# Two-layer trunk with FFN, mLSTM, gated linear attention and LRU branches

A Trainium2 kernel in raw Bass, and a series of changes to it. Each change is traced through the code, then its result is given.

The kernel keeps 544 token columns on chip, 512 of a prompt and 4 for each of 8 sample sequences, and runs two layers over them. Weight blocks are loaded into `stage`, split by the scalar engine into a high part `wh` and by the vector engine into a low part `wl`, and multiplied in three passes into the two `pair` buffers of PSUM. The four banks of `Q` hold what each head needs besides: scores, transposes, state updates, sample outputs, column sums. The engines are ordered by hand with counting semaphores whose thresholds are computed from the layer `L` and the head `i`. Within one engine, `Chain.link` makes an instruction complete before the next one is issued.

## The inputs

The reference program's inputs, by name, type and shape:

~~~text
x_prompt: float32 [1, 512, 1024]
x_sample: float32 [8, 4, 1024]
state_mlstm_C: float32 [2, 8, 4, 256, 128]
state_mlstm_n: float32 [2, 8, 4, 128]
state_mlstm_m: float32 [2, 8, 4]
state_gla_S: float32 [2, 8, 4, 128, 256]
state_lru_h: float32 [2, 8, 1024]
state_lru_conv: float32 [2, 8, 3, 1024]
norm_ffn1: float32 [2, 1024]
w_ffn1_in: float32 [2, 1024, 5632]
w_ffn1_out: float32 [2, 2816, 1024]
norm_mix: float32 [2, 1024]
w_in: float32 [2, 1024, 11288]
b_ml_if: float32 [2, 8]
g_ml_norm: float32 [2, 1024]
w_gla_lr2: float32 [2, 16, 512]
b_gla_gate: float32 [2, 512]
g_gla_norm: float32 [2, 1024]
w_conv: float32 [2, 4, 1024]
b_conv: float32 [2, 1024]
w_lru_a: float32 [2, 8, 128, 128]
b_lru_a: float32 [2, 1024]
w_lru_i: float32 [2, 8, 128, 128]
b_lru_i: float32 [2, 1024]
lru_lambda: float32 [2, 1024]
w_out: float32 [2, 1024, 1024]
norm_ffn2: float32 [2, 1024]
w_ffn2_in: float32 [2, 1024, 5632]
w_ffn2_out: float32 [2, 2816, 1024]
norm_final: float32 [1024]
~~~

## The kernel

This version passes the check below. Parts that the changes do not touch are left out, as marked.

~~~python
from contextlib import ExitStack
import concourse.bass as bass
from concourse import mybir
F32 = mybir.dt.float32
F32R = mybir.dt.float32r
I32 = mybir.dt.int32
ALU = mybir.AluOpType
ACT = mybir.ActivationFunctionType
ds = bass.ds
P = 128
D = 1024
KT = D // P
DEPTH = 2
T = 512
SEQS, TS = 8, 4
NS = SEQS * TS
N = T + NS
HALF = N // 2
FF = 2816
HEADS = 4
DK = 128
DV = D // HEADS
C = 128
NC = T // C
EPS = 1e-6
NEG = -1e30
LEVELS = [64, 32, 16, 8, 4, 2, 1]
NL = len(LEVELS)
SM = DV + P
NLS = 2
FF_HALVES = [12, 10]
assert sum(FF_HALVES) * P == FF
W_SLOT = 2048
FFN_BLOCKS = sum(FF_HALVES) + 2 * KT
FFN_TILES = 2 * sum(FF_HALVES) + 2 * KT
HEAD_BLOCKS, HEAD_TILES = 4, 8
LRU_BLOCKS, LRU_TILES = 3, 6
MIX_BLOCKS = 2 * HEADS * HEAD_BLOCKS + KT // 2 * LRU_BLOCKS
GATE_TILES = 2
MIX_TILES = GATE_TILES + 2 * HEADS * HEAD_TILES + KT // 2 * LRU_TILES
OUT_BLOCKS, OUT_TILES = KT // 2, KT
BLK_MIX = FFN_BLOCKS
BLK_OUT = BLK_MIX + MIX_BLOCKS
BLK_FFN2 = BLK_OUT + OUT_BLOCKS
LAYER_BLOCKS = BLK_FFN2 + FFN_BLOCKS
TILE_MIX = FFN_TILES
TILE_OUT = TILE_MIX + MIX_TILES
TILE_FFN2 = TILE_OUT + OUT_TILES
LAYER_TILES = TILE_FFN2 + FFN_TILES
V_MIX, V_FFN2, V_NEXT, V_GML, V_GGLA = 0, 8, 16, 24, 32
V_CONV, V_BCONV, V_BA, V_BI, V_LAM, V_BGLA = 40, 72, 80, 88, 96, 104
V_COLS = 108
V_FIRST = DEPTH * V_COLS
V_ALL = V_FIRST + KT
GATE_W = KT * P
STORES = 2 + HEADS * 3 + HEADS * 2 + 4
def spread(ap, dim, n):
    shape = list(ap.shape)
    shape[dim] = n
    return ap.broadcast_to(shape)
class Chain:
    def __init__(self, eng, sem, ready):
        self.eng, self.sem, self.ready, self.n = eng, sem, ready, 0
        self.spare = eng.alloc_register(f"{sem.name}_spare")
        eng.reg_mov(self.spare, 1)
    def hold(self):
        self.eng.reg_alu(self.spare, self.spare, 1, ALU.max)
    def end(self):
        self.eng.wait_ge(self.ready, self.spare)
    def restart(self):
        self.hold()
        self.eng.sem_clear(self.sem)
        self.n = 0
    def link(self, ins):
        self.n += 1
        ins.then_inc(self.sem, 1)
        self.eng.wait_ge(self.sem, self.n)
CONST_LOADS = 9
def trunk(nc, x_T, w_up1, w_down1, w_mix, w_gates, w_o, w_up2, w_down2, vec, b_if, w_lr2, w_ra, w_ri, consts, level_masks,
          m0, c0, n0, s0, h0, conv0, o_y, o_pc, o_pm, o_ps, o_ph, o_pconv,
          o_sc, o_sn, o_sm, o_ss, o_sh, o_sconv, rows_dram):
    with ExitStack() as ctx:
        def sb(name, shape, dt=F32, where=ctx):
            return where.enter_context(nc.sbuf_tensor(name, shape, dt))
        def sem(name):
            return ctx.enter_context(nc.semaphore(name))
# ... lines 87 to 93 left out
        V = sb("vectors", [P, V_ALL])
# ... lines 95 to 100 left out
        sq = sb("sq", [P, N])
        xg = sb("xg", [P, N])
        sd = sb("sd", [P, N])
        rstd = sb("rstd", [P, N])
# ... lines 105 to 138 left out
        CS = sb("CS", [P, SEQS, DV], where=heads)
# ... lines 140 to 145 left out
        cols = sb("cols", [P, 8], where=heads)
        lr2 = sb("lr2", [P, P], where=heads)
        heads.close()
        lru = ExitStack()
# ... lines 150 to 167 left out
        def psum(name, shape):
            return ctx.enter_context(nc.psum_tensor(name, shape, F32))
        pair = [psum("stream_a", [P, 2, 512]), psum("stream_b", [P, 2, 512])]
        Q = psum("mix", [P, 4, 512])
# ... lines 172 to 193 left out
        rows_stored = sem("rows_stored")
        root_done = sem("root_done")
        head_samples = sem("head_samples")
        heads_done = sem("heads_done")
        state_stored = sem("state_stored")
# ... lines 199 to 204 left out
        a_scores, a_kw, a_u, a_c = sem("a_scores"), sem("a_weights"), sem("a_update"), sem("a_state")
        a_den, a_out, a_h, a_us = sem("a_denominator"), sem("a_out"), sem("a_h"), sem("a_sample_update")
        a_mean, a_hc, a_sq, a_sqs = sem("a_mean"), sem("a_centred"), sem("a_squares"), sem("a_square_sum")
        a_var = sem("a_var")
        b_lr, b_cs = sem("b_lr_loaded"), sem("b_state_loaded")
        b_z, b_zin, b_ln, b_diff, b_exp = sem("b_z"), sem("b_z_in"), sem("b_ln"), sem("b_diff"), sem("b_exp")
        b_fac, b_ring, b_took = sem("b_factors"), sem("b_ring_full"), sem("b_ring_took")
        b_u, b_c, b_out, b_h = sem("b_update"), sem("b_state"), sem("b_out"), sem("b_h")
        b_us, b_sq, b_sqs, b_var = sem("b_sample_update"), sem("b_squares"), sem("b_square_sum"), sem("b_var")
        l_vec, l_w = sem("l_vectors_loaded"), sem("l_weights_loaded")
# ... lines 215 to 221 left out
        RB, SI, EM, Ex = seven[:, 0:4, :], seven[:, 4, :], seven[:, 5, :], seven[:, 6, :]
        glr = xg[64:80, :]
        kh, bc, eb = sq, acc, sd
        rr, aa = sd, (sq, xg)
        def halves(ap):
            return ap.rearrange("p (a b) -> p a b", a=2)
        def banks(p):
            return p[:, :, 0:HALF]
        block = ctx.enter_context(nc.Block())
        @block.sync
        def _(sp):
            sp.dma_start(V[:], vec).then_inc(vec_loaded, 16)
            def load(n, slot, src):
                sp.wait_ge(split_done, n + 1)
                width = src.shape[1]
                sp.dma_start(stage[:, slot, 0:width], src).then_inc(block_loaded[slot], 16)
# ... lines 238 to 269 left out
        def _(pool):
            pool.memset(eps_t[:], EPS)
            pool.memset(zero_t[:], 0.0)
            pool.memset(one_t[:], 1.0).then_inc(split_done, 2)
            pool.memset(rstdT[:], 1.0).then_inc(tile_done, 2)
            pool.memset(sdT[:], 1.0).then_inc(init_done, 1)
        @block.tensor
        def _(pe):
            def three_pass(out, lhs, rhs, first, last):
                (lh, ll), (rh, rl) = lhs, rhs
                for a, b, f, z in ((lh, rh, first, False), (ll, rh, False, False), (lh, rl, False, last)):
                    mm = [pe.matmul(out(h), a(h), b(h), start=f, stop=z) for h in range(2)]
                return mm[-1]
            def block_ready(n):
                pe.wait_ge(split_done, n + 3)
            def tile(t, slot, k_tiles, width, col, act=(xh, xl), weights=(wh, wl), late=None, fresh=None,
# ... lines 286 to 290 left out
                for k in ks:
# ... lines 292 to 295 left out
                    c0_ = k * width + col
                    mm = three_pass(lambda h: p[:, h, 0:HALF],
                                    [lambda h, w=w: w[:, c0_:c0_ + P] for w in weights],
                                    [lambda h, a=a: a[:, k, h * HALF:(h + 1) * HALF] for a in act],
                                    k == 0, k == k_tiles - 1)
                if ks[-1] == k_tiles - 1:
                    mm.then_inc(tile_done, count)
            def norm_squares():
                pe.wait_ge(const_loaded, 16 * CONST_LOADS)
                for h in range(2):
                    mm = pe.matmul(Q[:, h, 0:HALF], ones[:], acc[:, h * HALF:(h + 1) * HALF], start=True, stop=True)
                return mm
            def ffn_in_block(L, n, t, j, norm=None):
# ... lines 309 to 314 left out
            def ffn(L, first, first_tile, h_base, norm):
# ... lines 316 to 318 left out
                for half, tiles in enumerate(FF_HALVES):
# ... lines 320 to 328 left out
                    with pe.Fori(0, KT // 2) as i:
                        for j in range(2):
                            block_ready(i * 2 + (n + j))
                            tile(i * 2 + (t + j), j, tiles, P, 0, act=(hh, hl), weights=(wh[:, j], wl[:, j]),
                                 late=lambda left: pe.wait_ge(h_done, hd - left))
                    n, t = n + KT, t + KT
            def value_tiles(t, j):
                for which, starts in enumerate(([c * C for c in range(NC)], [N - C])):
                    pe.wait_ge(tile_free, t + which + 1)
                    for c, tok in enumerate(starts):
                        out = pair[which][:, c // 2, c % 2 * DV:(c % 2 + 1) * DV]
                        for k in range(KT):
                            for a, b, f, z in ((xh, wh, k == 0, False), (xl, wh, False, False),
                                               (xh, wl, False, k == KT - 1)):
                                mm = pe.matmul(out, a[:, k, tok:tok + C], b[:, j, k * DV:(k + 1) * DV],
                                               start=f, stop=z)
                    mm.then_inc(tile_done, 1)
            def pair_block(n, t, j, after_first=None, inside=((), ())):
                block_ready(n)
                for e in range(2):
                    done = 0
                    for k, between in inside[e]:
                        tile(t + e, e, KT, 2 * P, e * P, weights=(wh[:, j], wl[:, j]), ks=range(done, k))
                        between()
                        done = k
                    tile(t + e, e, KT, 2 * P, e * P, weights=(wh[:, j], wl[:, j]), ks=range(done, KT))
                    if after_first and e == 0:
                        after_first()
# ... lines 357 to 366 left out
            def sample_states(b_, v, out_col, lhs_of):
                for s_ in range(SEQS):
                    mm = pe.matmul(Q[:, b_, out_col + s_ * TS:out_col + (s_ + 1) * TS], lhs_of(s_, v),
                                   qs[:, T + s_ * TS:T + (s_ + 1) * TS], start=False, stop=s_ == SEQS - 1,
                                   skip_group_check=True)
                return mm
            def sample_updates(pair_, b_, done):
                for e in range(2):
                    mm = pe.matmul(Q[:, b_, e * DV:(e + 1) * DV], Kws[:, 2 * pair_ + e, :], val[0:NS, NC, 0:DV],
                                   start=True, stop=True)
                mm.then_inc(done, 1)
            def column_sum(src, b_, done):
                for h in range(2):
                    mm = pe.matmul(Q[:, b_ + h, 0:HALF], ones[:], src[:, h * HALF:(h + 1) * HALF], start=True, stop=True)
                mm.then_inc(done, 1)
            def mlstm_head(L, i):
                B = L * HEADS + i
                n = L * LAYER_BLOCKS + i * HEAD_BLOCKS + BLK_MIX
                t = L * LAYER_TILES + i * HEAD_TILES + (TILE_MIX + GATE_TILES)
                taken = L * (8 * HEADS) + i * 4 + 1
                pair_block(n, t, 0)
                block_ready(n + 1)
                value_tiles(t + 2, 1)
                pe.wait_ge(tile_free, t + 4)
                pe.wait_ge(root_done, L * (2 * HEADS) + i + 1)
                pe.wait_ge(head_samples, taken)
                for c in range(NC):
                    sl = slice(c * C, (c + 1) * C)
                    pe.matmul(Q[:, 0, sl], kT[:, sl], qT[:, sl], start=True, stop=True)
                for c in range(NC):
                    sl = slice(c * C, (c + 1) * C)
                    pe.transpose(Q[:, 1, sl], kT[:, sl], ident[:])
                sm = slice(T, N)
                pe.matmul(Q[0:NS, 2, 0:NS], kT[:, sm], qT[:, sm], start=True, stop=True)
                pe.transpose(Q[0:NS, 2, NS:NS + P], kT[:, sm], ident[:])
                pe.wait_ge(a_rows, B * 16 + 16)
                for c in range(NC + 1):
                    m = C if c < NC else NS
                    mm = pe.matmul(Q[0:m, 2, 200 + c:201 + c], RB[0:1, 3, c * C:c * C + m], ones[0:1, 0:1],
                                   start=True, stop=True)
                mm.then_inc(a_scores, 1)
                def updates():
                    pe.wait_ge(a_kw, B + 1)
                    for c in range(NC):
                        pe.matmul(Q[:, c, 0:DV + P], Kw[:, c, :], val[:, c, :], start=True, stop=True).then_inc(a_u, 1)
                def sample_out(v):
                    if v == 0:
                        pe.wait_ge(a_cs, B * 32 + 32)
                        pe.wait_ge(a_c, B * NC + NC)
                    pe.matmul(Q[:, 3, SM + v * NS:SM + (v + 1) * NS], val[0:NS, NC, v * P:(v + 1) * P],
                              wS[0:NS, sm], start=True, stop=False, skip_group_check=True)
                    if v < 2:
                        sample_states(3, v, SM + v * NS, lambda s_, v_: CS[:, s_, v_ * P:(v_ + 1) * P])
                pair_block(n + 2, t + 4, 0, updates,
                           ((), ((KT - 2, lambda: sample_out(0)),)))
                def over_chunks(v):
                    vs = slice(v * P, (v + 1) * P)
                    for c in range(NC):
                        sl = slice(c * C, (c + 1) * C)
                        mm = pe.matmul(Q[:, v, sl], val[:, c, vs], wS[:, sl], start=True, stop=c == 0)
                        if c:
                            mm = pe.matmul(Q[:, v, sl], Cst[:, c - 1, vs], qs[:, sl], start=False, stop=True)
                    return mm
                over_chunks(2)
                sample_out(1)
                sample_out(2)
                pe.matmul(Q[:, 3, SM + 2 * NS:SM + 3 * NS], ones[:], qn[:], start=False, stop=True,
                          skip_group_check=True)
                pe.matmul(Q[:, 3, SM + 3 * NS:SM + 3 * NS + SEQS], Kts[:], Ex[0:NS, T + TS - 1:N:TS],
                          start=True, stop=True).then_inc(a_den, 1)
                over_chunks(0)
                over_chunks(1).then_inc(a_out, 1)
                def mean():
                    pe.wait_ge(a_h, B + 1)
                    column_sum(wS, 0, a_mean)
                    sample_updates(0, 2, a_us)
                def third():
                    pe.wait_ge(head_samples, taken + 1)
                    sample_updates(2, 2, a_us)
                pair_block(n + 3, t + 6, 1, mean, ((), ((2, lambda: sample_updates(1, 3, a_us)), (6, third))))
                pe.wait_ge(a_sqs, B + 1)
                column_sum(hsq[:, 0], 0, a_var)
                pe.wait_ge(head_samples, taken + 2)
                sample_updates(3, 3, a_us)
            def gla_head(L, i):
                B = L * HEADS + i
                n = L * LAYER_BLOCKS + i * HEAD_BLOCKS + (BLK_MIX + HEADS * HEAD_BLOCKS)
                t = L * LAYER_TILES + i * HEAD_TILES + (TILE_MIX + GATE_TILES + HEADS * HEAD_TILES)
                def decays():
                    pe.wait_ge(b_lr, B * 16 + 16)
                    pe.wait_ge(root_done, L * (2 * HEADS) + HEADS + 1 + i)
                    for h in range(2):
                        mm = pe.matmul(Q[:, h, 0:HALF], lr2[64:80, :], xg[64:80, h * HALF:(h + 1) * HALF],
                                       start=True, stop=True)
                    mm.then_inc(b_z, 1)
                pair_block(n, t, 0, inside=(((3, decays),), ()))
                block_ready(n + 1)
                value_tiles(t + 2, 1)
                sm = slice(T, N)
                def ring(r):
                    if r >= 4:
                        pe.wait_ge(b_took, B * 10 + (r - 3))
                    return r % 4
                def scores():
                    pe.wait_ge(b_fac, B + 1)
                    for r in range(NL + 1):
                        q = ring(r)
                        for c in range(NC):
                            sl = slice(c * C, (c + 1) * C)
                            lhs, rhs = (kT[:, sl], qT[:, sl]) if r == 0 else (seven[:, r - 1, sl], seven[:, r - 1, sl])
                            mm = pe.matmul(Q[:, q, sl], lhs, rhs, start=True, stop=True)
                        mm.then_inc(b_ring, 1)
                    q = ring(NL + 1)
                    for c in range(NC):
                        sl = slice(c * C, (c + 1) * C)
                        mm = pe.transpose(Q[:, q, sl], kh[:, sl], ident[:])
                    mm.then_inc(b_ring, 1)
                    q = ring(NL + 2)
                    pe.transpose(Q[0:NS, q, P:2 * P], kh[:, sm], ident[:])
                    pe.matmul(Q[0:NS, q, 0:NS], kT[:, sm], qT[:, sm], start=True, stop=True)
                    for e in range(NLS):
                        lv = seven[:, NL - NLS + e, sm]
                        mm = pe.matmul(Q[0:NS, q, (e + 1) * NS:(e + 2) * NS], lv, lv, start=True, stop=True)
                    mm.then_inc(b_ring, 1)
                pair_block(n + 2, t + 4, 0, scores)
                pe.wait_ge(b_took, B * 10 + 10)
                for c in range(NC):
                    pe.matmul(Q[:, c, 0:DV], Kw[:, c, :], val[:, c, 0:DV], start=True, stop=True).then_inc(b_u, 1)
                def sample_out(v):
                    if v == 0:
                        pe.wait_ge(b_cs, B * 16 + 16)
                        pe.wait_ge(b_c, B * NC + NC)
                    pe.matmul(Q[:, 3, SM + v * NS:SM + (v + 1) * NS], val[0:NS, NC, v * P:(v + 1) * P],
                              wS[0:NS, sm], start=True, stop=False, skip_group_check=True)
                    sample_states(3, v, SM + v * NS, lambda s_, v_: CS[:, s_, v_ * P:(v_ + 1) * P])
                def outputs():
                    for v in range(2):
                        vs = slice(v * P, (v + 1) * P)
                        for c in range(NC):
                            sl = slice(c * C, (c + 1) * C)
                            mm = pe.matmul(Q[:, v, sl], val[:, c, vs], wS[:, sl], start=True, stop=c == 0)
                            if c:
                                mm = pe.matmul(Q[:, v, sl], Cst[:, c - 1, vs], qs[:, sl], start=False, stop=True)
                    mm.then_inc(b_out, 1)
                    sample_updates(0, 2, b_us)
                taken = L * (8 * HEADS) + i * 4 + (4 * HEADS + 1)
                def second():
                    pe.wait_ge(b_h, B + 1)
                    sample_updates(1, 3, b_us)
                def third():
                    pe.wait_ge(head_samples, taken + 1)
                    sample_updates(2, 2, b_us)
                pair_block(n + 3, t + 6, 1, outputs,
                           (((3, lambda: sample_out(0)), (6, lambda: sample_out(1))), ((4, second), (7, third))))
                pe.wait_ge(b_sqs, B + 1)
                column_sum(hsq[:, 0], 0, b_var)
                pe.wait_ge(head_samples, taken + 2)
                sample_updates(3, 3, b_us)
            def lru_pair(L, i, j2):
                pr = L * (KT // 2) + i * 2 + j2
                n = L * LAYER_BLOCKS + i * 6 + (BLK_MIX + 2 * HEADS * HEAD_BLOCKS + 3 * j2)
                t = L * LAYER_TILES + i * 12 + (TILE_MIX + GATE_TILES + 2 * HEADS * HEAD_TILES + 6 * j2)
                def gates(j):
                    if j2 == 0 and j == 0:
                        pe.wait_ge(l_w, L * 64 + i * 32 + 32)
                    pe.wait_ge(l_xc, pr * 2 + (j + 1))
                    pe.wait_ge(l_sig, pr * 2 + (j + 1))
                    for w_, b_ in ((wra, 0), (wri, 2)):
                        for h in range(2):
                            mm = pe.matmul(Q[:, b_ + h, 0:HALF], w_[:, 2 * j2 + j, :], xc[:, j, h * HALF:(h + 1) * HALF],
                                           start=True, stop=True)
                    mm.then_inc(l_ri, 1)
                s0_ = j2 % 2
                pair_block(n, t, s0_)
                pair_block(n + 1, t + 2, 1 - s0_, lambda: gates(0))
                gates(1)
                pair_block(n + 2, t + 4, s0_)
            with pe.Fori(0, DEPTH) as L:
                ffn(L, 0, 0, 0, L * (3 * KT) + KT)
# ... lines 546 to 553 left out
                with pe.Fori(0, OUT_BLOCKS // 2) as i:
                    for j in range(2):
# ... lines 556 to 558 left out
                        for ks in (range(KT - 2), range(KT - 2, KT)) if j == 0 else (range(KT),):
                            for e in range(2):
                                tile(t + e, e, KT, 2 * P, e * P, act=(mh, ml), weights=(wh[:, j], wl[:, j]), ks=ks,
                                     late=lambda left: pe.wait_ge(m_ready, L * KT + (KT - left)))
                ffn(L, BLK_FFN2, TILE_FFN2, sum(FF_HALVES), L * (3 * KT) + 3 * KT)
            pe.wait_ge(acc_ready, DEPTH * 3 * KT + KT)
            norm_squares().then_inc(norm_sum, 1)
        @block.scalar
        def _(act):
            chain = Chain(act, act_chain, init_done)
            act.wait_ge(init_done, 1)
            for h in range(2):
                if h:
                    act.wait_ge(vec_loaded, 16)
                ks = slice(h * (KT // 2), (h + 1) * (KT // 2))
                act.dma_start(x[:, ks, :], x_T[:, ks, :]).then_inc(x_loaded[h], 16)
            col = 0
# ... lines 576 to 582 left out
            def ln_1p_exp_neg_abs(dst, src, done):
                chain.link(act.activation(dst, src, ACT.Abs))
                chain.link(act.activation(dst, dst, ACT.Exp, scale=-1.0))
                act.activation(dst, dst, ACT.Ln, bias=one_t[0:dst.shape[0], :]).then_inc(done, 1)
            def split_hi(nh, slot, through, width):
                act.wait_ge(block_loaded[slot], nh * 16 + 16)
                act.wait_ge(tile_done, through + 3)
                act.activation(wh[:, slot, 0:width], stage[:, slot, 0:width], ACT.Copy).then_inc(hi_done, 1)
            def high_part(m, g_col):
                act.activation(xh[:, m, :], x[:, m, :], ACT.Copy, scale=V[:, ds(g_col, 1)]).then_inc(xh_ready, 1)
# ... lines 593 to 613 left out
            def tile_taken(t):
                act.wait_ge(tile_free, t + 3)
            def squares(t, m, g_col):
                tile_taken(t)
                high_part(m, g_col)
                act.activation(sq[:], x[:, m, :], ACT.Square).then_inc(sq_ready, 1)
# ... lines 620 to 656 left out
            def head_root():
                act.activation(halves(hsq[:, 1, :]), banks(Q[:, 0:2]), ACT.Sqrt, bias=eps_t[:],
                               scale=1.0 / DV).then_inc(root_done, 1)
            def mlstm_head(L, i):
                B = L * HEADS + i
# ... lines 662 to 675 left out
                for c in range(NC):
                    sl = slice(c * C, (c + 1) * C)
                    act.activation(Ex[:, sl], Ex[:, sl], ACT.Exp, bias=cols[:, c:c + 1])
                act.activation(Ex[0:NS, T:N], Ex[0:NS, T:N], ACT.Exp, bias=cols[0:NS, NC:NC + 1]).then_inc(a_ex, 1)
                gates = gate_tiles(t + 4)
# ... lines 681 to 690 left out
                head_root()
                act.wait_ge(head_samples, L * (8 * HEADS) + i * 4 + 5)
                act.dma_start(o_sc[L, i], CS[:]).then_inc(state_stored, 16)
                act.dma_start(o_sn[L, i], nS[:, 1, :]).then_inc(state_stored, 16)
            def gla_head(L, i, last=False):
                B = L * HEADS + i
                nh = L * (LAYER_BLOCKS // 2) + i * (HEAD_BLOCKS // 2) + (BLK_MIX + HEADS * HEAD_BLOCKS) // 2
                t = L * LAYER_TILES + i * HEAD_TILES + (TILE_MIX + GATE_TILES + HEADS * HEAD_TILES)
                stored = L * (16 * STORES) + i * 32 + (32 + 48 * HEADS)
                chain.restart()
                act.wait_ge(b_zin, B + 1)
                if not last:
                    act.dma_start(lr2[64:80, :], w_lr2[L, i + 1]).then_inc(b_lr, 16)
                ln_1p_exp_neg_abs(seven[:, 1, :], seven[:, 0, :], b_ln)
                act.wait_ge(state_stored, stored)
                act.dma_start(CS[:], s0[L, i]).then_inc(b_cs, 16)
                split_hi(nh + 1, 0, t + 1, 2 * D)
                act.wait_ge(b_diff, B + 1)
                inv = 1.0 / 16.0
                act.activation(seven[:, 0:NL - NLS, 0:T], seven[:, 0:NL - NLS, 0:T], ACT.Exp, scale=inv)
                act.activation(seven[:, NL - NLS:NL, :], seven[:, NL - NLS:NL, :], ACT.Exp, scale=inv)
                act.activation(eb[:], bc[:], ACT.Exp, scale=inv)
                act.activation(kh[:], kh[:], ACT.Exp, scale=inv).then_inc(b_exp, 1)
                split_hi(nh + 1, 1, t + 3, 2 * D)
                gates = gate_tiles(t + 4)
                next(gates)
                split_hi(nh + 2, 0, t + 5, 2 * D)
                act.wait_ge(b_c, B * NC + NC)
                act.dma_start(o_ps[L, i], Cst[:, NC - 1, 0:DV]).then_inc(state_stored, 16)
                next(gates)
                act.wait_ge(b_h, B + 1)
                act.activation(hsq[:], Hh[:], ACT.Square).then_inc(b_sq, 1)
                next(gates, None)
                split_hi(nh + 2, 1, t + 7, 2 * D)
                act.wait_ge(b_var, B + 1)
                head_root()
                act.wait_ge(head_samples, L * (8 * HEADS) + i * 4 + (4 * HEADS + 5))
                act.dma_start(o_ss[L, i], CS[:]).then_inc(state_stored, 16)
            def lru_pair(L, i, j2):
# ... lines 730 to 745 left out
                def gelu(v):
                    tile_taken(t + 2 + v)
                    act.activation(lyg[:, v, :], lyg[:, v, :], ACT.Gelu_apprx_tanh).then_inc(l_act, 1)
                def split(b):
                    split_hi(nh + (3 * j2 + b) // 2, (3 * j2 + b) % 2, t + 2 * b - 3, 2 * D)
# ... lines 751 to 760 left out
            def mix(L):
# ... lines 762 to 769 left out
                act.wait_ge(rows_stored, L * 16 + 16)
                act.dma_start(lr2[64:80, :], w_lr2[L, 0]).then_inc(b_lr, 16)
                with act.Fori(0, HEADS) as i:
                    mlstm_head(L, i)
# ... lines 774 to 801 left out
        def _(dve):
# ... lines 803 to 806 left out
            def tile_ready(t):
                dve.wait_ge(tile_done, t + 3)
# ... lines 809 to 816 left out
            def split_lo(n, slot, width):
                dve.wait_ge(hi_done, n + 1)
                tt_(wl[:, slot, 0:width], stage[:, slot, 0:width], wh[:, slot, 0:width].bitcast(F32),
                    ALU.subtract).then_inc(split_done, 1)
# ... lines 821 to 826 left out
            def residual(t, slot, m, scale):
                tile_ready(t)
                stt(halves(x[:, m, :]), banks(pair[slot]), scale, halves(x[:, m, :]),
                    ALU.mult, ALU.add).then_inc(tile_free, 1)
                dve.wait_ge(tile_free, t + 3)
            def clear_acc():
                chain.restart()
                link(dve.memset(acc[:], 0.0))
            def reciprocal_norm(k):
                dve.wait_ge(sd_ready, k + 1)
                chain.restart()
                link(dve.reciprocal(rstd[:], sd[:]))
# ... lines 839 to 879 left out
            dve.wait_ge(tile_free, 2)
            dve.memset(t8[:], 0.0).then_inc(root_done, 1)
            dve.wait_ge(root_done, 1)
            dve.memset(t8[:], 0.0).then_inc(head_samples, 1)
            dve.wait_ge(head_samples, 1)
            dve.memset(t8[:], 0.0).then_inc(l_sig, 1)
            dve.wait_ge(l_sig, 1)
# ... lines 887 to 895 left out
            for l in range(DEPTH):
                s_ = slice(l * KT, (l + 1) * KT)
                lam = V[:, l * V_COLS + V_LAM:l * V_COLS + V_LAM + KT]
                link(ts_(t8[:, 0:KT], lam, -1.0, 0.0, ALU.mult, ALU.max))
# ... lines 900 to 902 left out
            def gate_rows(L):
                R = [merged[0:HEADS, r, :] for r in range(KT)]
# ... lines 905 to 935 left out
            def take_values(t):
                take_prompt_values(t)
                take_sample_values(t + 1)
            def take_prompt_values(t):
                tile_ready(t)
                tt_(val[:, 0:NC, 0:DV], pair[0][:].rearrange("p a (b v) -> p (a b) v", b=2),
                    spread(rstdT[:, 0:NC].unsqueeze(2), 2, DV), ALU.mult).then_inc(tile_free, 1)
                dve.wait_ge(tile_free, t + 3)
            def take_sample_values(t):
                tile_ready(t)
                ts_(val[0:NS, NC, 0:DV], pair[1][C - NS:C, 0, 0:DV], rstdT[C - NS:C, NC:NC + 1], None,
                    ALU.mult).then_inc(tile_free, 1)
                dve.wait_ge(tile_free, t + 3)
            def take_gate(L, i, t, slot, v, acts, kind, g_col, between=None):
                take(t, slot, tg[:])
                if between:
                    between()
                dve.wait_ge(gate_act, acts + 1)
                if kind == "silu":
                    link(tt_(Gm[:, v, :], Gm[:, v, :], tg[:], ALU.mult))
                if kind == "branch":
                    link(stt(Gm[:, v, :], Gm[:, v, :], V[:, ds(g_col, 1)], tg[:], ALU.mult, ALU.mult))
# ... lines 958 to 966 left out
            def sample_states(decay, pair_, b_, updated, B, number):
                dve.wait_ge(updated, B * 4 + (pair_ + 1))
                for e in range(2):
                    s_ = 2 * pair_ + e
                    k = T + s_ * TS + TS - 1
                    ins = stt(CS[:, s_, :], CS[:, s_, :], decay[:, k:k + 1], Q[:, b_, e * DV:(e + 1) * DV],
                              ALU.mult, ALU.add)
                ins.then_inc(head_samples, 1)
                dve.wait_ge(head_samples, number * 4 + (pair_ + 2))
            def square_sum(squared, k, done):
                dve.wait_ge(squared, k + 1)
                tt_(hsq[:, 0, :], hsq[:, 0, :], hsq[:, 1, :], ALU.add).then_inc(done, 1)
                dve.wait_ge(done, k + 1)
            def merge_head(i, first, number, done=None):
                dve.wait_ge(root_done, number + 2)
                link(dve.reciprocal(hsq[:, 1, :], hsq[:, 1, :]))
                r = spread(hsq[:, 1, :].unsqueeze(1), 1, 2)
# ... lines 984 to 993 left out
            def mlstm_head(L, i, first=False):
                B = L * HEADS + i
# ... lines 996 to 999 left out
                gcol = L * V_COLS + i * 2 + V_GML
                chain.restart()
                if not first:
                    take(t, 0, qT[:])
                    take(t + 1, 1, kT[:], DK ** -0.5)
                    split_lo(n + 2, 0, 2 * D)
                if first:
                    take_values(t + 2)
                dve.wait_ge(a_si, B + 1)
                link(tt_(qs[:], qT[:], SI, ALU.mult))
                if not first:
                    take_values(t + 2)
                split_lo(n + 3, 1, 2 * D)
                link(tt_(Ex[:, 0:T].rearrange("p (c t) -> p c t", c=NC),
                         RB[:, 0, 0:T].rearrange("p (c t) -> p c t", c=NC),
                         spread(neg_p[:].unsqueeze(1), 1, NC), ALU.add))
                link(tt_(Ex[0:NS, T:N], RB[0:NS, 0, T:N], neg_s[:], ALU.add))
                dve.wait_ge(a_scores, B + 1)
                link(dve.tensor_copy(cols[0:NS, NC:NC + 1], Q[0:NS, 2, 200 + NC:201 + NC]))
                dve.tensor_copy(cols[:, 0:NC], Q[:, 2, 200:200 + NC]).then_inc(a_exin, 1)
                dve.wait_ge(a_ex, B + 1)
                exv = Ex[:, 0:T].rearrange("p (c t) -> p c t", c=NC)
                link(tt_(wS[:, 0:T], Ex[:, 0:T], Q[:, 0, :], ALU.mult))
                link(tt_(wS[0:NS, T:N], Ex[0:NS, T:N], Q[0:NS, 2, 0:NS], ALU.mult))
                link(tt_(Kw[:], Q[:, 1, :].rearrange("p (c t) -> p c t", c=NC),
                         spread(exv[:, :, C - 1:C], 2, P), ALU.mult))
                link(dve.tensor_copy(Kts[:], Q[0:NS, 2, NS:NS + P]))
                tt_(Kws[:], spread(Kts[:].unsqueeze(1), 1, SEQS),
                    spread(Ex[0:NS, T + TS - 1:N:TS].unsqueeze(2), 2, P), ALU.mult).then_inc(a_kw, 1)
                dve.wait_ge(a_cs, B * 32 + 32)
                link(tt_(qn[:].rearrange("p (s t) -> p s t", t=TS), qs[:, T:N].rearrange("p (s t) -> p s t", t=TS),
                         spread(nS[:, 0, :].unsqueeze(2), 2, TS), ALU.mult))
                take_gate(L, i, t + 4, 0, 0, acts, "sigmoid", None)
                for c in range(NC):
                    states(c, DV + P, lambda c: SI[:, c * C + C - 1:(c + 1) * C], lambda c: c, a_u, a_c, B * NC)
                if not first:
                    merge_head(i - 1, True, number - 1)
                take_gate(L, i, t + 5, 1, 1, acts + 1, "sigmoid", None)
                split_lo(n + 4, 0, 2 * D)
                dve.wait_ge(a_den, B + 1)
                for sl, den in ((slice(0, T), Q[:, 2, :]), (slice(T, N), Q[:, 3, SM + 2 * NS:SM + 3 * NS])):
                    link(stt(tg[:, sl], den, -1.0, EM[:, sl], ALU.mult, ALU.max))
                    link(tt_(tg[:, sl], tg[:, sl], den, ALU.max))
                link(dve.reciprocal(tg[:], tg[:]))
                link(tt_(nS[:, 1, :], nS[:, 0, :], SI[:, T + TS - 1:N:TS], ALU.mult))
                link(tt_(Hh[:, :, T:N], Q[:, 3, SM:SM + 2 * NS].rearrange("p (v t) -> p v t", v=2),
                         spread(tg[:, T:N].unsqueeze(1), 1, 2), ALU.mult))
                link(tt_(nS[:, 1, :], nS[:, 1, :], Q[:, 3, SM + 3 * NS:SM + 3 * NS + SEQS], ALU.add))
                dve.wait_ge(a_out, B + 1)
                link(tt_(Hh[:, :, 0:T], Q[:, 0:2, :], spread(tg[:, 0:T].unsqueeze(1), 1, 2), ALU.mult))
                tt_(wS[:], Hh[:, 0, :], Hh[:, 1, :], ALU.add).then_inc(a_h, 1)
                take_gate(L, i, t + 6, 0, 0, acts + 2, "branch", gcol)
                dve.wait_ge(a_mean, B + 1)
                for v in range(2):
                    ins = stt(halves(Hh[:, v, :]), banks(Q[:, 0:2]), -1.0 / DV, halves(Hh[:, v, :]), ALU.mult, ALU.add)
                ins.then_inc(a_hc, 1)
                sample_states(SI, 0, 2, a_us, B, number)
                sample_states(SI, 1, 3, a_us, B, number)
                square_sum(a_sq, B, a_sqs)
                take_gate(L, i, t + 7, 1, 1, acts + 3, "branch", gcol + 1)
                link(tt_(Hh[:], Hh[:], Gm[:], ALU.mult))
                split_lo(n + 5, 1, 2 * D)
                sample_states(SI, 2, 2, a_us, B, number)
                sample_states(SI, 3, 3, a_us, B, number)
            def gla_head(L, i, first=False):
                B = L * HEADS + i
                number = L * (2 * HEADS) + i + HEADS
                n = L * LAYER_BLOCKS + i * HEAD_BLOCKS + (BLK_MIX + HEADS * HEAD_BLOCKS)
                t = L * LAYER_TILES + i * HEAD_TILES + (TILE_MIX + GATE_TILES + HEADS * HEAD_TILES)
                acts = L * (8 * HEADS) + i * 4 + 4 * HEADS
                gcol = L * V_COLS + i * 2 + V_GGLA
                chain.restart()
                dve.wait_ge(b_z, B + 1)
                z, l_, la = seven[:, 0, :], seven[:, 1, :], seven[:, 2, :]
                ts_(halves(z), banks(Q[:, 0:2]), V[:, ds(L * V_COLS + i + V_BGLA, 1)], None,
                    ALU.add).then_inc(b_zin, 1)
                take(t, 0, qT[:], DK ** -0.5)
                dve.wait_ge(b_ln, B + 1)
                link(stt(la, z, 0.0, l_, ALU.min, ALU.subtract))
                link(dve.tensor_tensor_scan(bc[:], reset[:], la, 0.0, ALU.mult, ALU.add))
                for l in range(NL):
# ... lines 1081 to 1111 left out
                def ring(r):
                    dve.wait_ge(b_ring, B * 10 + (r + 1))
# ... lines 1114 to 1137 left out
                for c in range(NC):
                    states(c, DV, lambda c_: eb[:, c_ * C + C - 1:(c_ + 1) * C], lambda c_: c_, b_u, b_c, B * NC)
                merge_head(HEADS - 1 if first else i - 1, first, number - 1)
                take_gate(L, i, t + 6, 0, 0, acts + 2, "branch", gcol)
                dve.wait_ge(b_out, B + 1)
                dve.tensor_copy(Hh[:, :, 0:T], Q[:, 0:2, :])
                dve.tensor_copy(Hh[:, :, T:N], Q[:, 3, SM:SM + 2 * NS].rearrange("p (v t) -> p v t", v=2)).then_inc(b_h, 1)
                sample_states(eb, 0, 2, b_us, B, number)
                square_sum(b_sq, B, b_sqs)
                sample_states(eb, 1, 3, b_us, B, number)
                take_gate(L, i, t + 7, 1, 1, acts + 3, "branch", gcol + 1,
                          between=lambda: sample_states(eb, 2, 2, b_us, B, number))
                split_lo(n + 5, 1, 2 * D)
                sample_states(eb, 3, 3, b_us, B, number)
                link(tt_(Hh[:], Hh[:], Gm[:], ALU.mult))
            def lru_pair(L, i, j2):
# ... lines 1154 to 1157 left out
                def at(j):
                    return i * 4 + (2 * j2 + j)
                def take_x(j):
                    tile_ready(t + j)
                    tt_(lxp[:, j, 3:3 + HALF], pair[j][:, 0, 0:HALF], rstd[:, 0:HALF], ALU.mult)
                    tt_(lxp[:, j, 3 + HALF:3 + T], pair[j][:, 1, 0:T - HALF], rstd[:, HALF:T], ALU.mult)
                    tt_(lxs[:, j, :, 3:3 + TS],
                        pair[j][:, 1, T - HALF:HALF].rearrange("p (s t) -> p s t", t=TS),
                        rstd[:, T:N].rearrange("p (s t) -> p s t", t=TS), ALU.mult).then_inc(tile_free, 1)
                    dve.wait_ge(tile_free, t + (j + 3))
                    dve.wait_ge(l_vec, L * 32 + 32)
                    link(dve.tensor_copy(lxs[:, j, :, 0:3], cv0[:, at(j), :, :]))
# ... lines 1170 to 1184 left out
                def recur(j):
# ... lines 1186 to 1192 left out
                    link(tt_(ii[:, j], ii[:, j], tt[:, j], ALU.mult))
                    starts = slice(T, N, TS)
                    link(tt_(t8[:], aa[j][:, starts], h0t[:, at(j), :], ALU.mult))
                    link(tt_(ii[:, j, starts], ii[:, j, starts], t8[:], ALU.add))
# ... lines 1197 to 1200 left out
                def take_y(v):
                    take(t + 2 + v, v, lyg[:, v, :])
                def split(b):
                    split_lo(n + b, (3 * j2 + b) % 2, 2 * D)
# ... lines 1205 to 1270 left out
def _layout(inputs):
# ... lines 1272 to 1277 left out
    def up(w):
        w = w.reshape(DEPTH, KT, P, 2, FF // P, P)
        return w.transpose(0, 4, 2, 1, 3, 5).reshape(DEPTH, FF // P, P, 2 * D)
# ... lines 1281 to 1288 left out
    def blocks(w):
        n = w.shape[2] // (2 * P)
        return w.reshape(DEPTH, KT, P, n, 2 * P).transpose(0, 3, 2, 1, 4).reshape(DEPTH, n, P, 2 * D)
# ... lines 1292 to 1297 left out
    for q, k, v, o, br in ((mq, mk, mv, mo, 0), (gq, gk, gv, gg, 1)):
        for h in range(HEADS):
            c1, c2 = slice(h * DK, (h + 1) * DK), slice(h * DV, (h + 1) * DV)
            order += [q[..., c1], k[..., c1], v[..., c2], o[..., c2], mg[..., br * D + h * DV:br * D + (h + 1) * DV]]
    for j in range(KT // 2):
        c2 = slice(j * 2 * P, (j + 1) * 2 * P)
        order += [lx[..., c2], ly[..., c2], mg[..., 2 * D + j * 2 * P:2 * D + (j + 1) * 2 * P]]
    out["w_mix"] = blocks(np.concatenate(order, axis=2))
# ... lines 1306 to 1309 left out
    def feat(v):
        return v.reshape(DEPTH, -1, P).transpose(0, 2, 1)
# ... lines 1312 to 1341 left out
_OUTS = {
# ... lines 1343 to 1347 left out
def kernel(**inputs):
# ... lines 1349 to 1354 left out
    for name, v in _layout(inputs).items():
        arrays[f"in_{name}"] = v
        args[name] = nc.dram_tensor(f"in_{name}", v.shape, mb.dt.from_np(v.dtype), kind="ExternalInput").ap()
    for name, shape in _OUTS.items():
        args[name] = nc.dram_tensor(f"out_{name}", shape, mb.dt.float32, kind="ExternalOutput").ap()
    args["rows_dram"] = nc.dram_tensor("rows_scratch", (HEADS, 4 * N), mb.dt.float32, kind="Internal").ap()
# ... lines 1361 to 1376 left out
~~~

## The check

Each version is built for the chip and then run in the instruction-level simulator with its race detector on. The run must end, and the outputs must be finite and agree with the reference within bounds. A version can fail by a data race (a PSUM bank conflict among them), a semaphore race, a deadlock, NaN or inf, wrong values, a read of memory that it has not written, or a refusal by the build. The simulator fills memory that was never written with NaN and refuses most reads of bytes that still belong to an earlier tile.

## Change 1, to the kernel above

~~~diff
--- before.py
+++ after.py
@@ -440,14 +440,13 @@
                     pe.wait_ge(a_h, B + 1)
                     column_sum(wS, 0, a_mean)
                     sample_updates(0, 2, a_us)
-                def third():
-                    pe.wait_ge(head_samples, taken + 1)
-                    sample_updates(2, 2, a_us)
-                pair_block(n + 3, t + 6, 1, mean, ((), ((2, lambda: sample_updates(1, 3, a_us)), (6, third))))
+                    sample_updates(1, 3, a_us)
+                pair_block(n + 3, t + 6, 1, mean)
                 pe.wait_ge(a_sqs, B + 1)
                 column_sum(hsq[:, 0], 0, a_var)
-                pe.wait_ge(head_samples, taken + 2)
-                sample_updates(3, 3, a_us)
+                for e in (2, 3):
+                    pe.wait_ge(head_samples, taken + (e - 1))
+                    sample_updates(e, e, a_us)
             def gla_head(L, i):
                 B = L * HEADS + i
                 n = L * LAYER_BLOCKS + i * HEAD_BLOCKS + (BLK_MIX + HEADS * HEAD_BLOCKS)
~~~

The change issues `sample_updates(1, 3, a_us)` inside `mean` and moves the third sample update behind the `a_var` column sum, next to the fourth. Two things are to be checked: whether every read of bank 3 of `Q` by the vector engine precedes the `a_h` increment, and whether the vector engine reaches `a_sqs` and each awaited `head_samples` count without needing an `a_us` increment that comes later.

`sample_updates(1, 3, a_us)` fills columns 0 to 511 of bank 3, and `mean` issues it after `pe.wait_ge(a_h, B + 1)`. The reads by `states` are counted in `a_c`, for which `sample_out(0)` has already waited. After `a_den` the vector engine reads the bank for `den`, for `Hh[:, :, T:N]` and for the second `nS[:, 1, :]` sum. Each goes through `link`, which waits for that instruction's increment, before `tt_(wS[:], Hh[:, 0, :], Hh[:, 1, :], ALU.add).then_inc(a_h, 1)`. All of them are over when the bank is rewritten.

The first two `sample_states` calls need `a_us` at `B * 4 + 1` and `B * 4 + 2`, and both increments come from `mean`. `square_sum`, which gives `a_sqs`, stands directly behind these calls. `head_samples` starts at 1 and gains 4 per head, so it enters at `taken`; the two calls bring it to `taken + 1` and `taken + 2`, the counts awaited for `e` = 2 and 3. The third `a_us` increment is first wanted by `sample_states(SI, 2, 2, a_us, B, number)`, after `square_sum`, so no circle closes.

Verdict: it passes the check.

Result: the version passed the check.

## Change 2, on top of change 1

~~~diff
--- before.py
+++ after.py
@@ -451,14 +451,13 @@
                 B = L * HEADS + i
                 n = L * LAYER_BLOCKS + i * HEAD_BLOCKS + (BLK_MIX + HEADS * HEAD_BLOCKS)
                 t = L * LAYER_TILES + i * HEAD_TILES + (TILE_MIX + GATE_TILES + HEADS * HEAD_TILES)
-                def decays():
-                    pe.wait_ge(b_lr, B * 16 + 16)
-                    pe.wait_ge(root_done, L * (2 * HEADS) + HEADS + 1 + i)
-                    for h in range(2):
-                        mm = pe.matmul(Q[:, h, 0:HALF], lr2[64:80, :], xg[64:80, h * HALF:(h + 1) * HALF],
-                                       start=True, stop=True)
-                    mm.then_inc(b_z, 1)
-                pair_block(n, t, 0, inside=(((3, decays),), ()))
+                pe.wait_ge(b_lr, B * 16 + 16)
+                pe.wait_ge(root_done, L * (2 * HEADS) + HEADS + 1 + i)
+                for h in range(2):
+                    mm = pe.matmul(Q[:, h, 0:HALF], lr2[64:80, :], xg[64:80, h * HALF:(h + 1) * HALF],
+                                   start=True, stop=True)
+                mm.then_inc(b_z, 1)
+                pair_block(n, t, 0)
                 block_ready(n + 1)
                 value_tiles(t + 2, 1)
                 sm = slice(T, N)
~~~

The change takes the decay matmuls of `gla_head` out of the first tile of `pair_block(n, t, 0)` and issues them, with their waits, before that block. Two things are to be checked: whether `b_lr` and `root_done` reach the awaited counts without any tile of that block, and whether the `root_done` wait covers every earlier read of banks 0 and 1 of `Q`.

`b_lr` gains 16 per load of `lr2`. Head 0's load is issued in `mix` before the mLSTM heads; head `i + 1`'s is issued in the scalar engine's `gla_head` of head `i`, after `b_zin`. Four loads per layer give `B * 16 + 16`, and none needs the new block. `root_done` starts at 1 and gains 1 per head, 8 per layer, so `L * (2 * HEADS) + HEADS + 1 + i` is reached with the preceding head's `head_root`. That activation reads the sums of the preceding head's `column_sum(hsq[:, 0], 0, ...)`, issued before this `gla_head` begins. Behind a GLA head, the `split_hi` in front of it asks for no tile beyond that head's own `t + 7`. The old place, `k` = 3 of tile `t`, also lay before any `tile_done` increment of the block, since `tile` signals only when `ks[-1] == k_tiles - 1`, so the move withholds no signal from any engine. Both counts arrive without a tile of the block.

That column sum is also the last writer of banks 0 and 1. The tensor engine issued it after `a_sqs` or `b_sqs`, which the vector engine gives behind its reads of `Q[:, 0:2]`. The only later reader is `head_root`, whose `root_done` increment sits on the reading activation itself; the remaining `sample_updates` use banks 2 and 3. The wait covers every read.

Verdict: it passes the check.

Result: the version passed the check.

## Change 3, on top of change 1

~~~diff
--- before.py
+++ after.py
@@ -418,7 +418,7 @@
                     if v < 2:
                         sample_states(3, v, SM + v * NS, lambda s_, v_: CS[:, s_, v_ * P:(v_ + 1) * P])
                 pair_block(n + 2, t + 4, 0, updates,
-                           ((), ((KT - 2, lambda: sample_out(0)),)))
+                           ((), ((KT // 2, lambda: sample_out(0)), (KT - 1, lambda: sample_out(1)))))
                 def over_chunks(v):
                     vs = slice(v * P, (v + 1) * P)
                     for c in range(NC):
~~~

The change calls `sample_out(0)` earlier in the second tile of `pair_block(n + 2, ...)` and adds a `sample_out(1)` call there, keeping the later one. Two things are to be checked: whether the repeated `sample_out(1)` starts its sum afresh and leaves the `sample_out(0)` columns of bank 3 intact, and whether `a_cs` and `a_c` reach the awaited counts before tile `t + 5` is complete.

`sample_out(1)` opens with a `start=True` matmul into columns 416 to 447 of bank 3, and the eight matmuls of `sample_states` add with `start=False`. Such an opening matmul clears the written-bits of the whole 2 KiB bank, keeps the data, and overwrites its own columns (the Trainium skill, "PSUM — Partial Sum Buffer"). The second call thus rebuilds the same sum instead of doubling it. `sample_out(0)` owns columns 384 to 415 and issues all nine of its matmuls in one call, so its cleared bits meet no further addition. `sample_out(2)` and the `qn` matmul remain adjacent.

`updates` runs between tiles `t + 4` and `t + 5`, so all four `a_u` increments precede the waits. The vector engine's four `states` calls, which raise `a_c` to `B * NC + NC`, stand ahead of `take_gate(L, i, t + 5, 1, 1, acts + 1, "sigmoid", None)`. The waits move from `k` = 6 to `k` = 4. Between these points the tensor engine gives no increment, since `tile` signals only when `ks[-1] == k_tiles - 1`; the loads behind `a_cs` are therefore deprived of no signal.

Verdict: it passes the check.

Result: the version passed the check.
